# A change to a kernel

A Trainium2 kernel in raw Bass. Each change is traced through the code before it is run; then its result is given, and at the end why.

## The inputs

From the reference program:

~~~python
D_MODEL = 1024
BATCH = 1
SEQ = 512
DEPTH = 2
GRID_W = 64
CTX_LEN = 256
EPS = 1e-6
F32 = jnp.float32
A_HEADS = 4
A_HEAD_DIM = 64
A_WIDTH = A_HEADS * A_HEAD_DIM
A_CHUNK = 128
B_HEADS = 8
B_NOPE = 64
B_ROPE = 32
B_QK = B_NOPE + B_ROPE
B_V = 64
B_WIDTH = B_HEADS * B_V
B_Q_RANK = 256
B_KV_RANK = 128
B_QBLOCK = 128
ROPE_THETA = 10000.0
C_HEADS = 4
C_DK = 64
C_DV = 64
C_KWIDTH = C_HEADS * C_DK
C_WIDTH = C_HEADS * C_DV
C_CHUNK = 64
D_MIX = A_WIDTH + B_WIDTH + C_WIDTH
IN_SPLITS = (A_WIDTH, A_WIDTH, B_Q_RANK, B_KV_RANK, B_ROPE, C_KWIDTH, C_KWIDTH, C_KWIDTH, C_WIDTH, C_WIDTH)
D_IN = sum(IN_SPLITS)
SPLIT_IDX = tuple(sum(IN_SPLITS[:i + 1]) for i in range(len(IN_SPLITS) - 1))
P_HEADS = 8
P_KEY_DIM = 256
P_N_KEYS = 128
P_N_EXPERTS = P_N_KEYS * P_N_KEYS
P_TOPK = 16
P_TOKEN_BLOCK = 128
kernel_name = 'hybrid_dit_gmlp_mla_hgrn2_peer'
_drawn_inputs = setup_inputs
def setup_inputs(seed: int = 0) -> dict:
    key = jax.random.key(seed)
    ks = jax.random.split(key, 26)
    def nrm(k, shape, scale=1.0):
        return jax.random.normal(k, shape, dtype=F32) * scale
    def gain(k, shape):
        return 1.0 + 0.02 * jax.random.normal(k, shape, dtype=F32)
    return {
        'x': nrm(ks[0], (BATCH, SEQ, D_MODEL)),
        'c': nrm(ks[1], (BATCH, D_MODEL)),
        'ctx': nrm(ks[2], (BATCH, CTX_LEN, D_MODEL)),
        'c_ctx': nrm(ks[3], (D_MODEL,)),
        'ln1_w': gain(ks[4], (DEPTH, D_MODEL)),
        'ln2_w': gain(ks[5], (DEPTH, D_MODEL)),
        'w_mod': nrm(ks[6], (DEPTH, D_MODEL, 6 * D_MODEL), 0.5 * D_MODEL ** -0.5),
        'b_mod': nrm(ks[7], (DEPTH, 6 * D_MODEL), 0.02),
        'w_in': nrm(ks[8], (DEPTH, D_MODEL, D_IN), D_MODEL ** -0.5),
        'w_out': nrm(ks[9], (DEPTH, D_MIX, D_MODEL), D_MIX ** -0.5),
        'a_norm_w': gain(ks[10], (DEPTH, A_WIDTH)),
        'a_w_s': nrm(ks[11], (DEPTH, A_HEADS, A_CHUNK, A_CHUNK), A_CHUNK ** -0.5),
        'a_b_s': gain(ks[12], (DEPTH, A_HEADS, A_CHUNK)),
        'b_q_norm_w': gain(ks[13], (DEPTH, B_Q_RANK)),
        'b_w_uq': nrm(ks[14], (DEPTH, B_Q_RANK, B_HEADS * B_QK), B_Q_RANK ** -0.5),
        'b_kv_norm_w': gain(ks[15], (DEPTH, B_KV_RANK)),
        'b_w_ukv': nrm(ks[16], (DEPTH, B_KV_RANK, B_HEADS * (B_NOPE + B_V)), B_KV_RANK ** -0.5),
        'b_q_head_norm_w': gain(ks[17], (DEPTH, B_QK)),
        'b_k_head_norm_w': gain(ks[18], (DEPTH, B_QK)),
        'c_lb_logits': nrm(ks[19], (DEPTH, 2, C_KWIDTH)),
        'c_out_norm_w': gain(ks[20], (DEPTH, C_DV)),
        'p_w_q': nrm(ks[21], (DEPTH, D_MODEL, P_HEADS * P_KEY_DIM), D_MODEL ** -0.5),
        'p_sub_keys': nrm(ks[22], (DEPTH, P_HEADS, 2, P_N_KEYS, P_KEY_DIM // 2), (P_KEY_DIM // 2) ** -0.5),
        'p_u': nrm(ks[23], (DEPTH, P_N_EXPERTS, D_MODEL), D_MODEL ** -0.5),
        'p_v': nrm(ks[24], (DEPTH, P_N_EXPERTS, D_MODEL), 1.0),
    }
def setup_inputs(seed=0):
    import zlib
    import numpy as np
    out = dict(_drawn_inputs(seed))
    spreads = {}
    factors = {'a_norm_w': 2.968,
     'a_b_s': 3.076,
     'b_q_norm_w': 7.634,
     'b_kv_norm_w': 4.848,
     'b_q_head_norm_w': 7.867,
     'b_k_head_norm_w': 6.51,
     'c_out_norm_w': 3.658}
    for name, (base, spread) in spreads.items():
        noise = np.random.default_rng([zlib.crc32(name.encode()), seed]).standard_normal(out[name].shape)
        drawn = base * np.exp(spread * noise) if base else spread * noise
        out[name] = __import__('jax').numpy.asarray(drawn.astype(out[name].dtype))
    for name, factor in factors.items():
        out[name] = (out[name] * factor).astype(out[name].dtype)
    return out
~~~

## The kernel

This version passes the check below. Parts that the changes do not touch are left out, as marked.

~~~python
from collections import defaultdict
from contextlib import ExitStack
import numpy as np
import concourse.bass as bass
from concourse import mybir
P = 128
DEPTH = 2
D = 1024
KD = D // P
NCTX, NLAT = 256, 512
T = NCTX + NLAT
NTT = T // P
# ... lines 13 to 15 left out
U32 = mybir.dt.uint32
# ... lines 17 to 26 left out
TB = 32
NTB = T // TB
# ... lines 29 to 34 left out
IN_TILES, OUT_TILES, WQ_TILES, EXPERT_TILES = 18, 8, 16, 256
LAYER_TILES = IN_TILES + OUT_TILES + WQ_TILES + EXPERT_TILES
PLAIN_TILES = IN_TILES + OUT_TILES + WQ_TILES
N_TILES = DEPTH * LAYER_TILES
# ... lines 39 to 60 stand in the diff
def route_order(layer):
    whole = [s // P for s, n in GATHERED[layer] if n == P]
    return whole + list(range(DENSE[layer][0] // P, NTT))
def segs_of(layer, context_too):
    return (LAT, CTX) if context_too or layer < DEPTH - 1 else (LAT,)
class Counts:
    def __init__(self):
        self.n = defaultdict(int)
        self.i, self.rate, self.entry = None, {}, {}
    def at(self, sem, count):
        return count if self.i is None else self.i * self.rate[sem] + count
    def upto(self, sem, k=1):
        self.n[sem] += k
        return self.at(sem, self.n[sem])
# ... lines 75 to 77 left out
        self.i, self.rate, self.entry = i, rate, dict(self.n)
    def leave(self, count):
        for sem in list(self.n):
            gained = self.n[sem] - self.entry.get(sem, 0)
            assert not gained or gained == self.rate.get(sem), (sem, gained, self.rate.get(sem))
            self.n[sem] = self.entry.get(sem, 0) + count * gained
        self.i = None
def build_program(nc, mod_pairs, mod_tiles, tiles, x_in, consts, params, bmod, cond, arow, aws, bw, keys, lblog, rope, expert_pairs, rows0, rows1, gates, out):
    sem_ctx = ExitStack()
    def semaphore(name):
        return sem_ctx.enter_context(nc.semaphore(name))
    raw_landed = [semaphore("raw_landed%d" % b) for b in range(RAW)]
    rows_landed = [semaphore("rows_landed%d" % b) for b in range(max(RINGS))]
# ... lines 91 to 93 left out
    dot_done = semaphore("dot_done")
    pick_gated = semaphore("pick_gated")
    pick_moved = semaphore("pick_moved")
# ... lines 97 to 104 stand in the diff
    y_ready = semaphore("y_ready")
    y_full = semaphore("y_full")
    g_stored = (semaphore("g_stored0"), semaphore("g_stored1"))
    g_landed = (semaphore("g_landed0"), semaphore("g_landed1"))
    hi_done = semaphore("hi_done")
    lo_done = semaphore("lo_done")
    tile_passed = semaphore("tile_passed")
# ... lines 112 to 114 left out
    psum_A_free = semaphore("psum_A_free")
# ... lines 116 to 186 left out
    gelu_ready = semaphore("gelu_ready")
    w_ready = semaphore("w_ready")
    out_stored = semaphore("out_stored")
    at = [((nc.sbuf_base + 31) // 32) * 32]
    def place(name, shape, dt=F32, offset=None):
        size = int(np.prod(shape[1:])) * 4
        if offset is None:
            offset = at[0]
            at[0] += (size + 31) // 32 * 32
        return nc.alloc_sbuf_tensor_at(name, shape, dt, offset=offset)
    xT = place("xT", [P, KD, T])
    raw = place("raw", [P, RAW, D])
    SH = at[0]
    split_hi = place("split_hi", [P, SPLIT, KD, P], F32R)
    split_lo = place("split_lo", [P, SPLIT, KD, P], F32R)
    HB = at[0]
    h_hi = place("h_hi", [P, KD, T], F32R)
    h_lo = place("h_lo", [P, KD, T], F32R)
# ... lines 205 to 217 left out
    def in_r(name, offset, shape, dt=F32):
        assert offset + int(np.prod(shape[1:])) * 4 <= nc.sbuf_usable_end - RB, name
        return place(name, shape, dt, RB + offset)
# ... lines 221 to 284 left out
    si = in_r("si", 23552, [P, NTT, WQ_TILES, TOPK], U32)
# ... lines 286 to 290 left out
    code = in_r("code", 38400, [P, 4, PH * TOPK], U32)
    best = in_r("best", 53248, [P, PH, TOPK])
    best_i = in_r("best_i", 53760, [P, PH, TOPK], U32)
    ab_i = in_r("ab_i", 54272, [P, 2, PH * TOPK], U32)
    ab_f = in_r("ab_f", 55296, [P, 2, PH * TOPK])
    sel = in_r("sel", 56320, [P, 3, P])
# ... lines 297 to 320 stand in the diff
    EX0 = [n + WQ_TILES for n in WQ0]
    uq = w_uq[:, 0:2048].rearrange("p (k n) -> p k n", k=2)
# ... lines 323 to 328 left out
    def pick(l, u):
        j = u // PICKS
        return j, u - j * PICKS == 0
    def tile_row(n):
        l, t = divmod(n, LAYER_TILES)
        assert t < PLAIN_TILES
        return l * PLAIN_TILES + t
    block = sem_ctx.enter_context(nc.Block())
# ... lines 337 to 341 left out
    def _(pe):
        seen = Counts()
        tile_n = [0]
        passed = [0]
        def mm(out_, lhsT, rhs, start, stop, last=False):
            ins = nc.tensor.matmul(out_, lhsT, rhs, start=start, stop=stop)
            if passed[0] and not last:
                ins.then_inc(tile_passed, passed[0])
                passed[0] = 0
            return ins
        def next_tile():
            n = tile_n[0]
            tile_n[0] += 1
            pe.wait_ge(hi_done, seen.upto(hi_done))
            pe.wait_ge(lo_done, seen.upto(lo_done))
            return n % SPLIT
        def three(out_, a_hi, a_lo, b_hi, b_lo, start, stop):
            mm(out_, a_hi, b_hi, start, False)
            mm(out_, a_hi, b_lo, False, False)
            return mm(out_, a_lo, b_hi, False, stop, last=stop)
# ... lines 362 to 372 left out
        def token_tile(segs):
# ... lines 374 to 376 left out
            for b, (s, n, _) in enumerate(segs):
                for t in range(n // P):
                    tok = slice(s + t * P, s + (t + 1) * P)
# ... lines 380 to 384 left out
        def sum_rows(segs, matrix, src, steps=1, rows=P):
            f = seen.bank(psum_A_free)
            pe.wait_ge(psum_A_free, seen.upto(psum_A_free, 2))
            for b, (s, n, _) in enumerate(segs):
                for k in range(steps):
                    ins = mm(psA[0:rows, f + b, 0:n], matrix, src(k)[:, s:s + n], k == 0, k == steps - 1,
                             last=k == steps - 1)
# ... lines 392 to 402 left out
        def norm(l, which):
# ... lines 404 to 406 left out
            for k in range(KD):
                pe.wait_ge(sq_ready, seen.upto(sq_ready))
                for b, (s, n, _) in enumerate(segs):
                    ins = mm(psA[:, f + b, 0:n], ones, sq[:, k % 2, s:s + n], k == 0, k == KD - 1,
                             last=b == len(segs) - 1)
# ... lines 412 to 424 left out
                    feature_tile("A", both if t in (4, 5) or 8 <= t < 12 else own)
# ... lines 426 to 442 left out
        def hgrn(l):
# ... lines 444 to 461 left out
            for i in range(NTT - 1):
                f = seen.bank(psum_V_free)
                pe.wait_ge(psum_V_free, seen.upto(psum_V_free, 2))
                for d in range(2):
                    c = (chunk_f, chunk_b)[d][i]
                    for t in range(2):
                        dt = 2 * d + t
                        ins = mm(psV[:, f, dt * P:(dt + 1) * P], khT[:, c, dt], ci[:, c, t * P:(t + 1) * P],
                                 True, True, last=dt == 3)
# ... lines 471 to 473 left out
            def scores(u):
# ... lines 475 to 479 left out
                for hd in range(2):
                    r = slice(64 * hd, 64 * hd + 64)
                    for half in range(2):
# ... lines 483 to 488 left out
                        ins = mm(psV[hs, f + hd, 448:512], lvl[r, 0, 0, hs], lvl[r, 1, 0, other], True, True,
                                 last=hd == 1 and half == 1)
                ins.then_inc(psum_V_full, 2)
            def output(u, fo):
                hp, s, tt, end = units[u]
                t = tt - s // P
                own_tokens = slice(tt * P, (tt + 1) * P)
                o_ = psA[:, fo, t * P:(t + 1) * P]
# ... lines 497 to 501 left out
                for hd in range(2):
                    h = 2 * hp + hd
                    for half in range(2):
                        hs = slice(64 * half, 64 * half + 64)
                        for far in range(2):
                            c0 = t * P + 64 * (half ^ far)
# ... lines 508 to 533 left out
        def attention(l):
# ... lines 535 to 584 left out
            def values(h, u, s, n, q, fo):
                pe.wait_ge(pt_ready, seen.upto(pt_ready))
                nt = NTT if s else NCTX // P
                end = (q + 1) * P == n
# ... lines 589 to 635 left out
                feature_tile("V", segs_of(l, False))
        def route(l):
# ... lines 638 to 649 left out
                feature_tile("A", segs)
# ... lines 651 to 653 left out
            for t0, count in GATHERED[l]:
                f = seen.bank(psum_A_free)
                pe.wait_ge(psum_A_free, seen.upto(psum_A_free, 2))
                for p0 in range(0, P, count):
                    for k in range(KD):
                        o_ = psA[p0:p0 + count, f + k // 4, (k % 4) * P:(k % 4 + 1) * P]
# ... lines 660 to 682 left out
            if l == 0:
                modulate(MOD_NEXT - mod_done[0])
                pe.wait_ge(mod_passed, MOD_LATER)
                pe.sem_inc(psum_V_full, 2)
        def build_gates(l):
            tb0, tb1 = gate_blocks(l)
            assert not passed[0]
            with pe.Fori(0, (tb1 - tb0) // 2) as i:
                seen.enter(i, {oh_ready: 2 * GROUPS, oh_first: 2 * GROUPS, psum_A_free: 2 * GROUPS})
                for g in range(2 * GROUPS):
# ... lines 693 to 696 left out
                    for j in range(4):
                        ins = mm(psA[:, f, j * P:(j + 1) * P], onehot[:, g % 4, 1, j], onehot[:, g % 4, 0, j], True, True,
                                 last=True)
                        if j == 1:
                            ins.then_inc(oh_passed, 1)
                    ins.then_inc(psum_A_full, 1)
            seen.leave((tb1 - tb0) // 2)
# ... lines 704 to 762 stand in the diff
                        ins = mm(o_, y_, ident2[:], True, True, last=True)
                ins.then_inc(y_full, 1)
        pe.wait_ge(inputs_landed, seen.upto(inputs_landed, 16 * 13))
        pe.wait_ge(cond_ready, seen.upto(cond_ready))
        pe.sem_inc(oh_passed, 3)
# ... lines 768 to 774 stand in the diff
            in_projection(l)
            pe.wait_ge(proj_ready, seen.upto(proj_ready))
# ... lines 777 to 785 left out
    @block.sync
    def _(sp):
        seen = Counts()
        def load(n, where=None):
            if n >= RAW:
                sp.wait_ge(hi_done, seen.at(hi_done, n - RAW + 1))
                sp.wait_ge(lo_done, seen.at(lo_done, n - RAW + 1))
# ... lines 793 to 807 left out
        def load_pair(n, where):
            sp.wait_ge(hi_done, seen.at(hi_done, n + 2 - RAW))
            sp.wait_ge(lo_done, seen.at(lo_done, n + 2 - RAW))
# ... lines 811 to 820 left out
        def later_modulation(first, count, n0):
            slots = [(n0 + n) % RAW for n in range(RAW)]
            for n, b in enumerate(slots):
                sp.wait_ge(hi_done, n0 - RAW + n + 1)
# ... lines 825 to 840 left out
        done = 0
        for l in range(DEPTH):
# ... lines 843 to 860 left out
            done = EX0[l] + EXPERT_TILES
    @block.gpsimd
    def _(pool):
        seen = Counts()
        for k in range(KD):
            pool.dma_start(xT[:, k, :], x_in[:, k, :]).then_inc(inputs_landed, 16)
# ... lines 867 to 875 left out
        for l in range(DEPTH):
# ... lines 877 to 882 left out
            pool.dma_start(keysT[:], keys[l]).then_inc(keys_landed, 16)
            tb0, tb1 = gate_blocks(l)
# ... lines 885 to 891 stand in the diff
                for g in range(2 * GROUPS):
                    pool.wait_ge(oh_passed, seen.at(oh_passed, base + g - 2 + (2 * GROUPS * steps if last else 0)))
                    pool.wait_ge(pool_chain, seen.upto(pool_chain))
                    if not last:
                        t = i * (2 * TB) + (tb0 * TB + 4 * (g + 1) + 2)
                        nc.gpsimd.tensor_copy(first_key[:, (g + 1) % 4], idxT[:, 0, bass.ds(t, 2)]).then_inc(pool_chain, 1)
                    elif g < 2 * GROUPS - 1:
                        t = (tb1 - 2) * TB + 4 * (g + 1) + 2
# ... lines 900 to 904 left out
            with pool.Fori(0, steps) as i:
                seen.enter(i, {oh_passed: 2 * GROUPS, pool_chain: 2 * GROUPS})
                first_one_hots(i, False)
            seen.leave(steps)
# ... lines 909 to 914 left out
                    .then_inc(g_landed[slot], 16)
            def gather(u):
# ... lines 917 to 933 stand in the diff
                    gather(u)
                pool.wait_ge(w_ready, seen.upto(w_ready, 2))
                if s + 2 < NSUPER:
                    load_gates(s + 2, s % 2)
        pool.wait_ge(x_ready, seen.upto(x_ready, 1 + 2 * DEPTH))
        pool.dma_start(out, xT[:, :, NCTX:T]).then_inc(out_stored, 16)
        pool.wait_ge(out_stored, 16)
    @block.scalar
    def _(act):
        seen = Counts()
        seen.n[psum_A_free] = 4
        A = nc.scalar.activation
        splits = [0]
        def split_to(end):
            while splits[0] < end:
                n = splits[0]
                splits[0] += 1
                if n % LAYER_TILES < PLAIN_TILES or n % 2 == 0:
                    act.wait_ge(raw_landed[n % RAW], seen.upto(raw_landed[n % RAW], 16))
                if n >= SPLIT:
                    act.wait_ge(tile_passed, seen.at(tile_passed, n - SPLIT + 1))
                A(split_hi[:, n % SPLIT].rearrange("p k n -> p (k n)"), raw[:, n % RAW, :], ACT.Copy).then_inc(hi_done, 1)
                act.wait_ge(hi_done, seen.upto(hi_done))
        def pair(f):
            return psA[:, f:f + 2, :].rearrange("p b n -> p (b n)")
        def norm(l, which):
            segs = segs_of(l, which == 0)
            t0 = segs[-1][0]
            for k in range(KD):
                if k >= 2:
                    act.wait_ge(sq_used, seen.upto(sq_used))
                A(sq[:, k % 2, t0:T], xT[:, k, t0:T], ACT.Square).then_inc(sq_ready, 1)
# ... lines 966 to 981 left out
        def copy_pair(f, segs, fn, dst, rows=slice(0, P), src_rows=None, **kw):
# ... lines 983 to 986 left out
        def in_projection(l):
            own = segs_of(l, False)
            both = segs_of(l, True)
            for t in range(IN_TILES):
# ... lines 991 to 1009 left out
                else:
                    dst = (av, ci)[(t - 14) // 2]
                    c0 = (t % 2) * P
# ... lines 1013 to 1073 left out
        def attention(l):
# ... lines 1075 to 1137 left out
            def evacuate(u, nkeys):
                f = seen.bank(psum_A_full)
                act.wait_ge(psum_A_full, seen.upto(psum_A_full, 2))
                A(pts[u % 2][:, 0:nkeys], pair(f)[:, 0:nkeys], ACT.Copy).then_inc(psum_A_free, 2)
                act.wait_ge(psum_A_free, seen.upto(psum_A_free, 2))
                act.sem_inc(pt_ready, 1)
            u = [0]
            def exponent(i):
# ... lines 1146 to 1156 left out
                act.sem_inc(exp_done, 1)
# ... lines 1158 to 1174 left out
        def mix_split():
            for k in range(KD):
                act.wait_ge(mix_lo, seen.upto(mix_lo))
                ins = A(h_hi[:, k, T0[0]:T], mixF[:, k, T0[0]:T], ACT.Copy)
            ins.then_inc(mix_ready, 1)
            act.wait_ge(mix_ready, seen.upto(mix_ready))
        def route(l):
            segs = segs_of(l, False)
            for t in range(WQ_TILES):
                split_to(min(WQ0[l] + t + 3, EX0[l] if l == 0 else EX0[l] + 2))
                f = seen.bank(psum_A_full)
                act.wait_ge(psum_A_full, seen.upto(psum_A_full, 2))
                copy_pair(f, segs, ACT.Copy, q_hp[:, t % 2]).then_inc(psum_A_free, 2)
                act.wait_ge(psum_A_free, seen.upto(psum_A_free, 2))
                act.sem_inc(q_ready, 1)
# ... lines 1190 to 1197 stand in the diff
                act.wait_ge(cand_raw, seen.upto(cand_raw))
                A(best[:], best[:], ACT.Exp).then_inc(cand_exp, 1)
                act.wait_ge(cand_exp, seen.upto(cand_exp))
                if tt < DENSE[l][0] // P:
# ... lines 1202 to 1204 left out
                A(idxT[:, :, tt * P:(tt + 1) * P],
                                psA[:, f, 0:384].rearrange("p (j t) -> p j t", j=3), ACT.Copy).then_inc(psum_A_free, 1)
                act.wait_ge(psum_A_free, seen.upto(psum_A_free, 1))
                act.sem_inc(sel_copied, 1)
            if l == 0:
                for b in range(RAW):
                    seen.n[raw_landed[b]] += 16 * MOD_NEXT // RAW
                split_to(EX0[l] + 2)
        def build_gates(l):
            tb0, tb1 = gate_blocks(l)
            with act.Fori(0, (tb1 - tb0) // 2) as i:
                seen.enter(i, {psum_A_full: 2 * GROUPS, psum_A_free: 2 * GROUPS, g_stored[0]: 16, g_stored[1]: 16})
                for b in range(2):
                    act.wait_ge(g_stored[b], seen.at(g_stored[b], seen.n[g_stored[b]]))
                    seen.n[g_stored[b]] += 16
                    for g in range(GROUPS):
                        f = seen.bank(psum_A_full)
                        act.wait_ge(psum_A_full, seen.upto(psum_A_full, 1))
                        A(g_buf[:, b, :, 4 * g:4 * g + 4],
                                        psA[:, f, :].rearrange("p (t i) -> p i t", t=4), ACT.Copy).then_inc(psum_A_free, 1)
                        act.wait_ge(psum_A_free, seen.upto(psum_A_free, 1))
                    act.sem_inc(gates_full, 1)
            seen.leave((tb1 - tb0) // 2)
        def experts(l):
            n = DENSE[l][1]
            def gelu(c, s):
# ... lines 1231 to 1247 stand in the diff
                    act.wait_ge(act_chain, seen.upto(act_chain))
# ... lines 1249 to 1275 stand in the diff
            act.sem_inc(g_stored[b], 16)
            seen.n[g_stored[b]] = 16
        EPS_COL, EPS96_COL = small[:, 150:151], small[:, 151:152]
# ... lines 1279 to 1302 left out
    def _(dve):
        seen = Counts()
        seen.n[psum_V_free] = 4
        V = nc.vector
        splits = [0]
        def split_one():
# ... lines 1309 to 1312 left out
            if n >= SPLIT:
                dve.wait_ge(tile_passed, seen.at(tile_passed, n - SPLIT + 1))
            dve.wait_ge(hi_done, seen.upto(hi_done))
            V.tensor_tensor(split_lo[:, n % SPLIT].rearrange("p k n -> p (k n)"), raw[:, n % RAW, :],
                            split_hi[:, n % SPLIT].rearrange("p k n -> p (k n)").bitcast(F32), ALU.subtract).then_inc(lo_done, 1)
            dve.wait_ge(lo_done, seen.upto(lo_done))
        def split_to(end):
            while splits[0] < end:
                split_one()
# ... lines 1322 to 1369 left out
        def hgrn(l):
# ... lines 1371 to 1388 left out
            for dt in range(4):
                b4 = cb[:, dt].rearrange("p (c t) -> p c t", t=P)
                end = b4[:, :, P - 1:P] if dt < 2 else b4[:, :, 0:1]
# ... lines 1392 to 1446 left out
            def decayed(u):
                hp, _, tt, _ = units[u]
                lvl = lvls[u % 3]
                c0 = tt * P
# ... lines 1451 to 1470 left out
            def collect(u):
                hp, s, tt, end = units[u]
# ... lines 1473 to 1478 left out
                o_ = mixF[:, 6 + hp, s:s + n]
# ... lines 1480 to 1617 left out
        def route(l):
# ... lines 1619 to 1646 left out
            for tt in route_order(l):
# ... lines 1648 to 1693 left out
                for two in range(2):
# ... lines 1695 to 1700 left out
                    V.tensor_tensor(eq_sum[:, :, 0:8], eq[:, :, 0:8], eq[:, :, 8:16], ALU.add).then_inc(dve_chain, 1)
                    dve.wait_ge(dve_chain, seen.upto(dve_chain))
                    V.tensor_tensor(eq_sum[:, :, 8:12], eq_sum[:, :, 0:4], eq_sum[:, :, 4:8], ALU.add).then_inc(dve_chain, 1)
                    dve.wait_ge(dve_chain, seen.upto(dve_chain))
                    V.tensor_tensor(eq_sum[:, :, 12:14], eq_sum[:, :, 8:10], eq_sum[:, :, 10:12], ALU.add).then_inc(dve_chain, 1)
                    dve.wait_ge(dve_chain, seen.upto(dve_chain))
                    V.tensor_tensor(sel[:, two], eq_sum[:, :, 12], eq_sum[:, :, 13], ALU.add).then_inc(dve_chain, 1)
                    dve.wait_ge(dve_chain, seen.upto(dve_chain))
                dve.wait_ge(cand_exp, seen.upto(cand_exp))
                V.tensor_reduce(small[:, 136:144], best[:], AX.X, ALU.add).then_inc(dve_chain, 1)
# ... lines 1711 to 1714 left out
                if tt in starts:
                    j = starts.index(tt)
                    count = GATHERED[l][j][1]
                    half = slice(0, count)
                    h1 = PH * count // P
                    for part, (i_, g_) in enumerate(((pick_i[half, j * PICKS:j * PICKS + count], pick_g[half, j * PICKS:j * PICKS + count]),
                                                     (spare_i[half], spare_g[half]))[0:P // count]):
                        c0 = slice(part * count, (part + 1) * count)
# ... lines 1723 to 1733 left out
            if l == 0:
                f = seen.bank(psum_V_full)
                dve.wait_ge(psum_V_full, seen.upto(psum_V_full, 2))
                n = slice(MOD_FIRST + MOD_FRONT + MOD_OWN, DEPTH * MOD_TILES)
                V.tensor_tensor(mod[:, n, :], psV[:, f, 0:2 * MOD_NEXT].rearrange("p (n j) -> p n j", j=2),
                                bm[:, n].unsqueeze(2).broadcast_to([P, MOD_NEXT, 2]), ALU.add).then_inc(psum_V_free, 2)
                dve.wait_ge(psum_V_free, seen.upto(psum_V_free, 2))
                for b in range(RAW):
                    seen.n[raw_landed[b]] += 16 * MOD_NEXT // RAW
                split_to(EX0[l] + 2)
# ... lines 1744 to 1750 stand in the diff
                    dve.wait_ge(oh_passed, seen.at(oh_passed, base + g - 2))
                    t = i * (2 * TB) + (tb0 * TB + 4 * g)
# ... lines 1753 to 1758 left out
            seen.leave((tb1 - tb0) // 2)
        def experts(l):
            s0, n = DENSE[l]
            unit = [0]
            share = UNITS[l] // NSUPER
            def product(c, s):
                dve.wait_ge(gelu_ready, 2 + (l * NSUPER + s) * 2 + c + 1)
                if c == 0:
                    dve.wait_ge(g_landed[s % 2], seen.upto(g_landed[s % 2], 16))
                g3 = gel[l][:, c].rearrange("p (b t) -> p b t", t=TB)
# ... lines 1769 to 1794 stand in the diff
                else:
                    dve.wait_ge(row_used, UNIT0[l] + u)
                    ins = V.scalar_tensor_tensor(y_, row, pick_w[:, u:u + 1], y_, ALU.mult, ALU.add)
                ins.then_inc(row_used, 1)
            def row_work(count):
                for _ in range(count):
                    k = unit[0]
                    unit[0] += 1
                    if k == 0:
                        dot(0)
                    elif k % 2 and (k + 1) // 2 < UNITS[l]:
# ... lines 1806 to 1855 stand in the diff
            dve.wait_ge(dve_chain, seen.upto(dve_chain))
        dve.wait_ge(inputs_landed, seen.upto(inputs_landed, 16 * 13))
        V.memset(small[:, 150:151], EPS)
        V.tensor_tensor(ident2[:], ident[:, 0:HALF], ident[:, HALF:P], ALU.add)
# ... lines 1860 to 1863 left out
        V.tensor_tensor(mod[:, 0:MOD_FIRST, :], psV[:, f, 0:2 * MOD_FIRST].rearrange("p (n j) -> p n j", j=2),
                        bm[:, 0:MOD_FIRST].unsqueeze(2).broadcast_to([P, MOD_FIRST, 2]), ALU.add).then_inc(psum_V_free, 4)
        dve.wait_ge(psum_V_free, seen.upto(psum_V_free, 4))
        def norm_scales(l, w):
            name = ("ln1", "ln2")[w]
            scale = mod[:, l * MOD_TILES + w * 24 + 8:l * MOD_TILES + w * 24 + 16, :]
            V.scalar_tensor_tensor(modA[:, l, w], scale, 1.0,
                                   par[:, l, PAR[name]:PAR[name] + 8].unsqueeze(2).broadcast_to([P, KD, 2]),
                                   ALU.add, ALU.mult).then_inc(dve_chain, 1)
# ... lines 1873 to 1878 left out
        dve.sem_inc(mod_ready, 1)
        dve.wait_ge(lb_exp, seen.upto(lb_exp))
        V.tensor_tensor(lb[:, 2, :], lb[:, 3, :], lb[:, 4, :], ALU.add).then_inc(dve_chain, 1)
# ... lines 1882 to 1943 left out
def kernel(x, c, ctx, c_ctx, ln1_w, ln2_w, w_mod, b_mod, w_in, w_out, a_norm_w, a_w_s, a_b_s,
# ... lines 1945 to 1948 left out
    A = np.asarray
# ... lines 1950 to 1959 left out
    tiles = np.empty((DEPTH * PLAIN_TILES, P, D), np.float32)
    expert_pairs = np.empty((DEPTH * EXPERT_TILES // 2, P, 2, D), np.float32)
    at = 0
    def put(block):
        nonlocal at
        tiles[at:at + len(block)] = block
        at += len(block)
    for l in range(DEPTH):
# ... lines 1968 to 1970 left out
        u = p_u[l].reshape(NK, P, KD, P).transpose(0, 3, 2, 1).reshape(NK, P, D)
        v = p_v[l].reshape(NK, P, D)
        block = expert_pairs[l * EXPERT_TILES // 2:(l + 1) * EXPERT_TILES // 2]
# ... lines 1974 to 1981 stand in the diff
    mod_tiles = mods[MOD_FIRST:]
    mod_pairs = mods[:MOD_FIRST].reshape(MOD_FIRST // 2, 2, P, KD, P).transpose(0, 2, 1, 3, 4)
# ... lines 1984 to 2020 left out
~~~

## The check

Each version is built for the chip and then run in the instruction-level simulator with its race detector on. The run must end, and the outputs must be finite and agree with the reference within bounds. A version can fail by a data race, a semaphore race, a deadlock, NaN or inf, wrong values, a read of memory that it has not written, or a refusal by the build. The simulator fills memory that was never written with NaN and refuses most reads of bytes that still belong to an earlier tile. The race detector takes semaphore waits and drains, with what follows from them, as order. Queue order serves between TensorE's matmuls and transposes, except in the row-tile case below; on another engine it does not order a compute instruction's write after an earlier compute instruction's read, whatever the distance. It also counts as data races, when nothing orders them, two engines on one PSUM bank and 32-partition quadrant, reads included; two matmuls from different row tiles of one tiling mode into one bank and quadrant; and two Pool instructions in which different Q7 cores both read or both write the same 16 partitions, the cores being counted from each operand's start partition. A wait on an engine's compute instruction covers its earlier compute instructions. Most reads of SBUF or PSUM bytes last written under another tensor's name are refused, padding included.

## Change 1, to the kernel above

~~~diff
--- before.py
+++ after.py
@@ -39,22 +39,29 @@
 MOD_SLOTS = MOD_FIRST // 2
 NSUPER = NK // 2
 RAW, SPLIT = 4, 4
-RINGS = (4, 6)
+RINGS = (5, 6)
 GROUPS = TB // 4
 PAR = {"ln1": 0, "ln2": 8, "bqn": 16, "bkvn": 18, "qhw": 19, "khw": 20, "qrw": 21, "krw": 22, "conorm": 23}
 NPAR = 24
 HALF = P // 2
-DENSE = ((NCTX, NLAT), (NCTX + P + HALF, NLAT - P - HALF))
-GATHERED = (((0, P), (P, P)), ((NCTX, P), (NCTX + P, HALF)))
+DENSE = ((NCTX + HALF, NLAT - HALF), (NCTX + P + HALF, NLAT - P - HALF))
+GATHERED = (((0, P), (P, P), (NCTX, HALF)), ((NCTX, P), (NCTX + P, HALF)))
 PICKS = PH * TOPK
 UNITS = tuple(sum(PICKS * n // P for _, n in g) for g in GATHERED)
 UNIT0 = (0, UNITS[0])
 PAIRS = ((0, 2, 16, 0), (2, 2, 8, 32), (4, 4, 4, 48), (8, 8, 2, 64))
 NCAND = 80
-RESIDENT = (tuple((2 * q + 1, 0, NLAT, q, 0) for q in range(4)),
-            tuple((k, 0, DENSE[1][1], k, 0) for k in range(6)) +
-            ((6, 0, 192, 0, 320), (6, 192, 320, 1, 320), (7, 0, 192, 2, 320), (7, 192, 320, 3, 320)))
-CYCLED = ((0, 2, 4, 6), ())
+def in_line(n):
+    pieces = []
+    for k in range(KD):
+        a, at_c = 0, k * n
+        while a < n:
+            b = min(n, a + 512 - (at_c + a) % 512)
+            pieces.append((k, a, b, (at_c + a) // 512, (at_c + a) % 512))
+            a = b
+    return tuple(pieces)
+RESIDENT = (in_line(DENSE[0][1]), in_line(DENSE[1][1]))
+U_BANKS = ((0, 0), (0, 3))
 def gate_blocks(layer):
     s, n = DENSE[layer]
     return s // TB, (s + n) // TB
@@ -97,8 +104,6 @@
     residents_added = semaphore("residents_added")
     rope_landed = semaphore("rope_landed")
     u_full = semaphore("u_full")
-    cycled_full = semaphore("cycled_full")
-    cycled_free = semaphore("cycled_free")
     resident_full = semaphore("resident_full")
     product_ready = semaphore("product_ready")
     whi_ready = semaphore("whi_ready")
@@ -297,24 +302,35 @@
     idxT = in_r("idxT", 58112, [P, 3, T])
     onehot = in_r("onehot", 0, [P, 4, 2, 4, P])
     g_buf = in_r("g_buf", 16384, [P, 2, P, TB])
-    pick_i = in_r("pick_i", 67328, [P, 2 * PICKS], U32)
-    pick_g = in_r("pick_g", 68352, [P, 2 * PICKS])
-    pick_w = in_r("pick_w", 69376, [P, 2 * PICKS])
-    spare_i = in_r("spare_i", 70400, [P, HALF], U32)
-    spare_g = in_r("spare_g", 70656, [P, HALF])
-    h_tok = place("h_tok", [P, KD, T], F32, HB)
+    pick_i = in_r("pick_i", 67328, [P, 2 * PICKS + HALF], U32)
+    pick_g = in_r("pick_g", 68608, [P, 2 * PICKS + HALF])
+    pick_w = in_r("pick_w", 69888, [P, 2 * PICKS + HALF])
+    spare_i = in_r("spare_i", 70912, [P, HALF], U32)
+    spare_g = in_r("spare_g", 71168, [P, HALF])
+    h_wide = place("h_wide", [P, 2 * KD, T], F32, HB)
     y_tok = place("y_tok", [P, KD, T], F32, HL)
+    y_last = in_r("y_last", 63232, [P, KD, P])
+    def h_token(j):
+        return h_wide[:, :, NCTX:NCTX + HALF] if j == 2 else h_wide[:, 0:KD, j * P:(j + 1) * P]
+    def as_h(ap, j):
+        return ap.rearrange("p (k t) -> p k t", t=HALF if j == 2 else P)
+    def y_token(j):
+        return y_last[:] if j == 2 else y_tok[:, :, j * P:(j + 1) * P]
     W_hi, W_lo, gel, g_in, rows = [], [], [], [], []
     for l in range(DEPTH):
         n, at_r = DENSE[l][1], 0
-        for bufs, name, shape, dt in ((W_hi, "W_hi", [P, 2, 2, n], F32R), (W_lo, "W_lo", [P, 2, 2, n], F32R),
+        for bufs, name, shape, dt in ((W_hi, "W_hi", [P, 2, n], F32R), (W_lo, "W_lo", [P, 2, n], F32R),
                                       (gel, "gel", [P, 2, n], F32), (g_in, "g_in", [P, 2, n // TB, 2 * TB], F32),
                                       (rows, "rows", [P, RINGS[l], 2 * D], F32)):
             bufs.append(in_r("%s%d" % (name, l), at_r, shape, dt))
             at_r += int(np.prod(shape[1:])) * 4
-        assert at_r <= 67328
+        assert at_r <= (63232, 67328)[l]
     psV = nc.alloc_psum_tensor("psV", [P, 4, 512], F32)
     psA = nc.alloc_psum_tensor("psA", [P, 4, 512], F32)
+    def resident(q):
+        return psV[:, q] if q < 4 else psA[:, q - 3]
+    def y_bank(j, c):
+        return psV[:, 0] if j == 2 else psA[:, 2 * j + c]
     IN0 = [l * LAYER_TILES for l in range(DEPTH)]
     OUT0 = [n + IN_TILES for n in IN0]
     WQ0 = [n + OUT_TILES for n in OUT0]
@@ -704,59 +720,50 @@
         def experts(l):
             s0, n = DENSE[l]
             tok = slice(s0, s0 + n)
-            def apply_u():
-                for c in range(2):
-                    w = next_tile()
-                    pe.wait_ge(gelu_ready, seen.upto(gelu_ready))
-                    for k in range(KD):
-                        ins = three(psA[:, c, 0:n], split_hi[:, w, k], split_lo[:, w, k],
-                                    h_hi[:, k, tok], h_lo[:, k, tok], k == 0, k == KD - 1)
-                    ins.then_inc(u_full, 1)
-                    passed[0] += 1
-            def resident(q):
-                return psV[:, q] if q < 4 else psA[:, q - 2]
-            def apply_v(parity, first=False, end=False):
-                w = [next_tile(), next_tile()]
-                def chunk(out_, k, a, b, start, stop):
-                    for c in range(2):
-                        ins = three(out_, split_hi[:, w[c], k], split_lo[:, w[c], k], W_hi[l][:, parity, c, a:b],
-                                    W_lo[l][:, parity, c, a:b], start and c == 0, stop and c == 1)
-                    return ins
+            def apply_u(c):
+                w = next_tile()
+                done = seen.upto(gelu_ready)
+                pe.wait_ge(gelu_ready, done + 1 if U_BANKS[l][0] == U_BANKS[l][1] else done)
+                for k in range(KD):
+                    ins = three(psA[:, U_BANKS[l][c], 0:n], split_hi[:, w, k], split_lo[:, w, k],
+                                h_hi[:, k, tok], h_lo[:, k, tok], k == 0, k == KD - 1)
+                ins.then_inc(u_full, 1)
+                passed[0] += 1
+            def apply_v(c, first=False, end=False):
+                w = next_tile()
+                pe.wait_ge(w_ready, seen.upto(w_ready))
                 pieces = RESIDENT[l]
                 for i, (k, a, b, q, c0) in enumerate(pieces):
-                    alone = all(p is pieces[i] or p[3] != q for p in pieces)
-                    ins = chunk(resident(q)[:, c0:c0 + b - a], k, a, b, first and c0 == 0, end and (alone or c0 > 0))
-                    if end and i == len(pieces) - 1:
-                        ins.then_inc(resident_full, 1)
-                    if i < len(CYCLED[l]):
-                        pe.wait_ge(cycled_free, seen.upto(cycled_free))
-                        chunk(psA[:, 2 + i % 2, 0:n], CYCLED[l][i], 0, n, True, True).then_inc(cycled_full, 1)
-                passed[0] += 2
+                    closing = all(p[3] != q for p in pieces[i + 1:])
+                    ins = three(resident(q)[:, c0:c0 + b - a], split_hi[:, w, k], split_lo[:, w, k], W_hi[l][:, c, a:b],
+                                W_lo[l][:, c, a:b], first and c0 == 0, end and closing)
+                if end:
+                    ins.then_inc(resident_full, 1)
+                passed[0] += 1
             pe.wait_ge(psum_A_free, seen.n[psum_A_free] + 4)
             pe.wait_ge(psum_V_free, seen.n[psum_V_free] + 4)
-            apply_u()
-            apply_u()
-            pe.wait_ge(w_ready, seen.upto(w_ready, 2))
-            apply_v(0, first=True)
-            rate = {hi_done: 8, lo_done: 8, gelu_ready: 4, cycled_free: 2 * len(CYCLED[l]), w_ready: 4}
-            with pe.Fori(0, (NSUPER - 2) // 2) as i:
+            apply_u(0)
+            apply_u(1)
+            for c in range(2):
+                apply_u(c)
+                apply_v(c, first=c == 0)
+            rate = {hi_done: 4, lo_done: 4, gelu_ready: 2, w_ready: 2}
+            with pe.Fori(0, NSUPER - 2) as i:
                 seen.enter(i, rate)
-                for parity in (1, 0):
-                    apply_u()
-                    pe.wait_ge(w_ready, seen.upto(w_ready, 2))
-                    apply_v(parity)
-            seen.leave((NSUPER - 2) // 2)
+                for c in range(2):
+                    apply_u(c)
+                    apply_v(c)
+            seen.leave(NSUPER - 2)
             tile_n[0] = EX0[l] + EXPERT_TILES - 2
-            pe.wait_ge(w_ready, seen.upto(w_ready, 2))
+            apply_v(0)
             apply_v(1, end=True)
             pe.wait_ge(y_ready, seen.upto(y_ready))
             pe.wait_ge(residents_added, seen.upto(residents_added))
-            pe.wait_ge(cycled_free, seen.n[cycled_free] + 2)
             for j, (_, count) in enumerate(GATHERED[l]):
                 for k in range(KD):
-                    y_ = y_tok[:, k, j * P:(j + 1) * P]
+                    y_ = y_token(j)[:, k]
                     c0 = k * count
-                    o_ = psA[:, 2 * j + c0 // 512, c0 % 512:c0 % 512 + count]
+                    o_ = y_bank(j, c0 // 512)[:, c0 % 512:c0 % 512 + count]
                     if count == P:
                         ins = nc.tensor.transpose(o_, y_, ident)
                     else:
@@ -768,7 +775,6 @@
         pe.sem_inc(psum_V_free, 4)
         pe.sem_inc(psum_A_free, 4)
         pe.sem_inc(gelu_ready, 2)
-        pe.sem_inc(cycled_free, 2)
         modulation()
         for l in range(DEPTH):
             norm(l, 0)
@@ -885,7 +891,7 @@
             pool.wait_ge(sel_copied, seen.upto(sel_copied, NTT - DENSE[l][0] // P))
             if l + 1 < DEPTH:
                 a_weights(l + 1)
-            base = 3 + l * (NLAT // TB) * GROUPS
+            base = 3 + l * (DENSE[0][1] // TB) * GROUPS
             steps = (tb1 - tb0) // 2 - 1
             nc.gpsimd.tensor_copy(first_key[:, 0], idxT[:, 0, tb0 * TB + 2:tb0 * TB + 4]).then_inc(pool_chain, 1)
             def first_one_hots(i, last):
@@ -917,17 +923,18 @@
                 b = u % RINGS[l]
                 if u >= RINGS[l]:
                     pool.wait_ge(row_used, UNIT0[l] + u - RINGS[l] + 1)
-                if u == PICKS and GATHERED[l][1][1] == HALF:
-                    pool.wait_ge(pick_moved, 32)
+                if u == last * PICKS:
+                    pool.wait_ge(pick_moved, 32 * (l + 1))
                 nc.gpsimd.indirect_dma_start(rows[l][:, b, :], None, (rows0, rows1)[l],
                                              bass.IndirectOffsetOnAxis(pick_i[:, u:u + 1], 0))\
                     .then_inc(rows_landed[b], 16)
             load_gates(0, 0)
             load_gates(1, 1)
             pool.wait_ge(picked, seen.upto(picked, len(GATHERED[l])))
-            if GATHERED[l][1][1] == HALF:
-                pool.dma_start(pick_i[HALF:P, PICKS:PICKS + HALF], spare_i[0:HALF]).then_inc(pick_moved, 16)
-                pool.dma_start(pick_g[HALF:P, PICKS:PICKS + HALF], spare_g[0:HALF]).then_inc(pick_moved, 16)
+            last = len(GATHERED[l]) - 1
+            cols = slice(last * PICKS, last * PICKS + HALF)
+            pool.dma_start(pick_i[HALF:P, cols], spare_i[0:HALF]).then_inc(pick_moved, 16)
+            pool.dma_start(pick_g[HALF:P, cols], spare_g[0:HALF]).then_inc(pick_moved, 16)
             share = UNITS[l] // NSUPER
             for s in range(NSUPER):
                 for u in range(s * share, (s + 1) * share):
@@ -1190,8 +1197,7 @@
             for j in range(len(GATHERED[l])):
                 f = seen.bank(psum_A_full)
                 act.wait_ge(psum_A_full, seen.upto(psum_A_full, 2))
-                A(h_tok[:, :, j * P:(j + 1) * P], psA[:, f:f + 2, :].rearrange("p b (k t) -> p (b k) t", t=P),
-                  ACT.Copy).then_inc(psum_A_free, 2)
+                A(h_token(j), as_h(psA[:, f:f + 2, :].rearrange("p b n -> p (b n)"), j), ACT.Copy).then_inc(psum_A_free, 2)
                 act.wait_ge(psum_A_free, seen.upto(psum_A_free, 2))
             act.sem_inc(htok_ready, 1)
             for tt in route_order(l):
@@ -1231,17 +1237,19 @@
                 act.wait_ge(u_full, seen.upto(u_full))
                 if s:
                     act.wait_ge(w_ready, (l * NSUPER + s - 1) * 2 + c + 1)
-                A(gel[l][:, c], psA[:, c, 0:n], ACT.Gelu).then_inc(gelu_ready, 1)
+                A(gel[l][:, c], psA[:, U_BANKS[l][c], 0:n], ACT.Gelu).then_inc(gelu_ready, 1)
             def high(c, s):
                 act.wait_ge(product_ready, seen.upto(product_ready))
-                A(W_hi[l][:, s % 2, c], gel[l][:, c], ACT.Copy).then_inc(whi_ready, 1)
+                if s:
+                    act.wait_ge(tile_passed, EX0[l] + 4 * s + 2 * c)
+                A(W_hi[l][:, c], gel[l][:, c], ACT.Copy).then_inc(whi_ready, 1)
             unit = [0]
             def weigh(count):
                 for _ in range(count):
                     u = unit[0]
                     unit[0] += 1
-                    if u == PICKS and GATHERED[l][1][1] == HALF:
-                        act.wait_ge(pick_moved, 32)
+                    if u == (len(GATHERED[l]) - 1) * PICKS:
+                        act.wait_ge(pick_moved, 32 * (l + 1))
                     w = pick_w[:, u:u + 1]
                     act.wait_ge(dot_done, UNIT0[l] + u + 1)
                     A(w, w, ACT.Gelu).then_inc(act_chain, 1)
@@ -1249,27 +1257,24 @@
                     A(w, w, ACT.Copy, scale=pick_g[:, u:u + 1]).then_inc(pick_gated, 1)
             for b in range(2):
                 act.wait_ge(g_stored[b], seen.at(g_stored[b], seen.n[g_stored[b]]))
-            gelu(0, 0)
-            high(0, 0)
-            gelu(1, 0)
+            end = EX0[l] + EXPERT_TILES
+            share = UNITS[l] // NSUPER
             split_to(EX0[l] + 4)
+            for c in range(2):
+                gelu(c, 0)
+                split_to(EX0[l] + 5 + c)
+                high(c, 0)
             for s in range(NSUPER):
-                base = splits[0]
-                share = UNITS[l] // NSUPER
-                high(1, s)
-                split_to(min(base + 1, EX0[l] + EXPERT_TILES))
-                weigh(1)
-                split_to(min(base + 2, EX0[l] + EXPERT_TILES))
-                if s + 1 < NSUPER:
-                    gelu(0, s + 1)
-                    high(0, s + 1)
-                weigh(1)
-                if s + 1 < NSUPER:
-                    gelu(1, s + 1)
-                split_to(min(base + 3, EX0[l] + EXPERT_TILES))
-                weigh(1)
-                split_to(min(base + 4, EX0[l] + EXPERT_TILES))
-                weigh(share - 3)
+                base = EX0[l] + 4 * s + 6
+                for c in range(2):
+                    if s + 1 < NSUPER:
+                        gelu(c, s + 1)
+                    split_to(min(base + 2 * c + 1, end))
+                    weigh(1)
+                    split_to(min(base + 2 * c + 2, end))
+                    if s + 1 < NSUPER:
+                        high(c, s + 1)
+                    weigh((share - 1) // 2 if c == 0 else share - 2 - (share - 1) // 2)
             assert unit[0] == UNITS[l]
             split_to(min(EX0[l] + EXPERT_TILES + 2, N_TILES))
         for b in range(2):
@@ -1744,7 +1749,7 @@
             dve.wait_ge(sel_copied, seen.upto(sel_copied))
         def build_gates(l):
             tb0, tb1 = gate_blocks(l)
-            base = 3 + l * (NLAT // TB) * GROUPS
+            base = 3 + l * (DENSE[0][1] // TB) * GROUPS
             with dve.Fori(0, (tb1 - tb0) // 2) as i:
                 seen.enter(i, {oh_passed: 2 * GROUPS})
                 for g in range(2 * GROUPS):
@@ -1769,26 +1774,21 @@
                 V.tensor_tensor(g3, g3, g_in[l][:, s % 2, :, c * TB:(c + 1) * TB], ALU.mult).then_inc(product_ready, 1)
             def low(c, s):
                 dve.wait_ge(whi_ready, seen.upto(whi_ready))
-                V.tensor_tensor(W_lo[l][:, s % 2, c], gel[l][:, c], W_hi[l][:, s % 2, c].bitcast(F32),
+                V.tensor_tensor(W_lo[l][:, c], gel[l][:, c], W_hi[l][:, c].bitcast(F32),
                                 ALU.subtract).then_inc(w_ready, 1)
             def add_chunk(ps, k, a, b):
                 return V.scalar_tensor_tensor(xT[:, k, s0 + a:s0 + b], ps, mod[:, l * 48 + 40 + k, 0:1],
                                               xT[:, k, s0 + a:s0 + b], ALU.mult, ALU.add)
-            def add_cycled(q):
-                if q < len(CYCLED[l]):
-                    dve.wait_ge(cycled_full, seen.upto(cycled_full))
-                    add_chunk(psA[:, 2 + q % 2, 0:n], CYCLED[l][q], 0, n).then_inc(cycled_free, 1)
             def dot(u):
                 j, _ = pick(l, u)
                 b = u % RINGS[l]
-                h_ = h_tok[:, :, j * P:(j + 1) * P]
-                row = rows[l][:, b, 0:D].rearrange("p (k t) -> p k t", t=P)
+                row = as_h(rows[l][:, b, 0:D], j)
                 dve.wait_ge(rows_landed[b], seen.upto(rows_landed[b], 16))
-                V.tensor_tensor_reduce(row, row, h_, 1.0, 0.0, ALU.mult, ALU.add, pick_w[:, u:u + 1]).then_inc(dot_done, 1)
+                V.tensor_tensor_reduce(row, row, h_token(j), 1.0, 0.0, ALU.mult, ALU.add, pick_w[:, u:u + 1]).then_inc(dot_done, 1)
             def accumulate(u):
                 j, first = pick(l, u)
                 row = rows[l][:, u % RINGS[l], D:2 * D].rearrange("p (k t) -> p k t", t=P)
-                y_ = y_tok[:, :, j * P:(j + 1) * P]
+                y_ = y_token(j)
                 dve.wait_ge(pick_gated, UNIT0[l] + u + 1)
                 if first:
                     ins = V.tensor_scalar(y_, row, pick_w[:, u:u + 1], None, ALU.mult)
@@ -1806,50 +1806,39 @@
                         dot((k + 1) // 2)
                     elif k < 2 * UNITS[l]:
                         accumulate(k // 2 - 1 if k % 2 == 0 else UNITS[l] - 1)
-            four = share == 4
+            end = EX0[l] + EXPERT_TILES
             dve.wait_ge(htok_ready, seen.upto(htok_ready))
-            product(0, 0)
-            low(0, 0)
             split_to(EX0[l] + 4)
+            for c in range(2):
+                product(c, 0)
+                split_to(EX0[l] + 5 + c)
+                low(c, 0)
             for s in range(NSUPER):
-                base = splits[0]
-                product(1, s)
-                row_work(1)
-                low(1, s)
-                split_to(min(base + 1, EX0[l] + EXPERT_TILES))
-                row_work(1 if four else 0)
-                split_to(min(base + 2, EX0[l] + EXPERT_TILES))
-                if s + 1 < NSUPER:
-                    product(0, s + 1)
-                row_work(1)
-                if s + 1 < NSUPER:
-                    low(0, s + 1)
-                row_work(1)
-                add_cycled(0)
-                row_work(1 if four else 0)
-                add_cycled(1)
-                split_to(min(base + 3, EX0[l] + EXPERT_TILES))
-                row_work(1)
-                add_cycled(2)
-                row_work(1)
-                split_to(min(base + 4, EX0[l] + EXPERT_TILES))
-                row_work(1)
-                add_cycled(3)
+                base = EX0[l] + 4 * s + 6
+                for c in range(2):
+                    if s + 1 < NSUPER:
+                        product(c, s + 1)
+                    row_work(1)
+                    split_to(min(base + 2 * c + 1, end))
+                    row_work(share - 2)
+                    split_to(min(base + 2 * c + 2, end))
+                    if s + 1 < NSUPER:
+                        low(c, s + 1)
+                    row_work(1)
             assert unit[0] == 2 * UNITS[l]
             split_to(min(EX0[l] + EXPERT_TILES + 2, N_TILES))
             dve.wait_ge(row_used, UNIT0[l] + UNITS[l])
             dve.sem_inc(y_ready, 1)
-            dve.wait_ge(cycled_free, 2 + NSUPER * sum(len(c) for c in CYCLED[0:l + 1]))
             dve.wait_ge(resident_full, seen.upto(resident_full))
             for k, a, b, q, c0 in RESIDENT[l]:
-                ins = add_chunk((psV[:, q] if q < 4 else psA[:, q - 2])[:, c0:c0 + b - a], k, a, b)
+                ins = add_chunk(resident(q)[:, c0:c0 + b - a], k, a, b)
             ins.then_inc(residents_added, 1)
             for j, (t0, count) in enumerate(GATHERED[l]):
                 dve.wait_ge(y_full, seen.upto(y_full))
                 which = 0 if t0 >= NCTX else 1
                 for k in range(KD):
                     c0 = k * count
-                    ins = V.scalar_tensor_tensor(xT[:, k, t0:t0 + count], psA[:, 2 * j + c0 // 512, c0 % 512:c0 % 512 + count],
+                    ins = V.scalar_tensor_tensor(xT[:, k, t0:t0 + count], y_bank(j, c0 // 512)[:, c0 % 512:c0 % 512 + count],
                                                  mod[:, l * 48 + 40 + k, which:which + 1], xT[:, k, t0:t0 + count],
                                                  ALU.mult, ALU.add)
             ins.then_inc(dve_chain, 1)
@@ -1974,8 +1963,9 @@
         u2 = u.reshape(NSUPER, 2, P, D).transpose(0, 2, 1, 3)
         v2 = v.reshape(NSUPER, 2, P, D).transpose(0, 2, 1, 3)
         block[0] = u2[0]
-        block[1:-1:2] = u2[1:]
-        block[2:-1:2] = v2[:-1]
+        for i in range(2):
+            block[1 + i:-1:2, :, 0] = u2[1:, :, i]
+            block[1 + i:-1:2, :, 1] = v2[:-1, :, i]
         block[-1] = v2[-1]
     assert at == DEPTH * PLAIN_TILES
     mods = np.concatenate([tiles_of(w_mod[l]) for l in range(DEPTH)])
~~~

### Trace

1. The hunks in order.
 - Constants: `RINGS` (5, 6). `DENSE[0]` = (320, 448). `GATHERED[0]` gains (256, 64). `RESIDENT` comes from `in_line`, `CYCLED` goes, and `U_BANKS` appears.
 - Semaphores: `cycled_full` and `cycled_free` are removed.
 - SBUF: `pick_*` widen to 320 columns, the spares move, and `h_wide`, `y_last` and single-buffered `W_hi/W_lo` appear.
 - PE: U and V tiles alternate.
 - Pool and DVE: `base`, `pick_moved` and `last` change.
 - ACT: the h copy, the `high` wait and the expert order change.
 - DVE: the expert order and the y reads change. Host: expert pairs are re-interleaved.

2. Bytes.
 - Layer 0: W_hi, W_lo and gel are 3584 each, g_in is 2·14·64·4 = 7168, rows is 5·8192 = 40960. The sum is 58880, under 63232.
 - Layer 1: 3·2560 + 5120 + 49152 = 61952, under 67328.
 - `y_last` spans 63232..67328, the tail of `idxT` (58112 + 9216 = 67328). `pick_i` ends at 68608, `pick_g` at 69888, `pick_w` at 71168.
 - `spare_i` at 70912..71168 lies on `pick_w` columns 256..319. `spare_g` ends at 71424, where the old end was 70912. `RB` is left out, so the total cannot be formed; the end of this group moves up by 512 bytes.

3. Does the `spare_i`/`pick_w` overlap race? `dot(256)` is the first write of those columns. It waits on `rows_landed` from `gather(256)`, which runs after `if u == last * PICKS: pool.wait_ge(pick_moved, 32 * (l + 1))`. The move out of `spare_i` has therefore landed. In layer 1 only 192 columns of `pick_w` are used, and `spare_i` is rewritten under its own name before its DMA. Waiting for all 32 (then 64) covers both DMAs on one semaphore, as the Trainium skill's DMA page asks for a full count.

4. Does `y_last` trample live `idxT`? Its first write is `accumulate(256)`, about fifty supers into experts. Gate building has finished by then, since U tiles follow it on PE. Pool's reads precede its gathers. Layer 1 rewrites `idxT` before reading it.

5. `h_wide` is [P, 16, 768] over `h_hi` and `h_lo`. `h_token(2)` uses tokens 256:320 of all 16 rows; dense matmuls read `h_hi/h_lo` from token 320. `y_tok` takes columns 0:256 only. PE transposes its sources in order j = 0, 1, 2, and ACT copies j after its `psum_A_full`; destinations 0:128, 128:256 and 256:320 never hit a source still to be read. The 1024 contiguous PSUM values view as 16×64, and `as_h` views the row the same way, so feature order agrees. Both partition halves are filled by `for p0 in range(0, P, count)`.

6. Bank rotation: three pairs, then four singles (tt 2..5), then 16·7 = 112. `f` stays even for pairs.

7. Gates: blocks 10..23 make 7 trips and 112 increments of `oh_passed`. `base` for layer 1 is 3 + 14·8 = 115, which matches. The SP store loop is left out.

8. Residents.
 - For n = 448 the pieces are (0,0,448,q0,c0), (1,0,64,q0,448), (1,64,448,q1,0), (2,0,128,q1,384) and so on, 3584 columns in q0..6. That is psV 0..3 and psA 1..3; U sits in psA 0.
 - For n = 320 there are 2560 columns in q0..4, so psA 1, with U in 0 and 3. Nothing overlaps.
 - Does a later `start` clear a partial sum? Only c0 == 0 starts, and it is issued first in its bank. Later pieces find bits clear and overwrite, the idiom the Trainium skill's PSUM page allows for disjoint columns. The second slice accumulates.

9. Tile order: U0, U1, then [U, V, U, V] 1 + 62 times, then V, V: 2 + 252 + 2 = 256. On the host, `block[1 + i:-1:2]` has 63 entries for each i, pairing `u2[1:]` with `v2[:-1]`, which matches. The rates 4, 4, 2, 2 match the gains. One pending `passed` enters and leaves the loop.

10. One U bank in layer 0: U number n waits for `gelu_ready` n + 2, and the initial 2 plus n gelus gives exactly that. Layer 1 waits n + 1 beyond 128, which covers bank reuse two U tiles later.

11. Single W buffers. V(c, s-1) is tile EX0 + 4s - 1 + 2c, so passed means EX0 + 4s + 2c, exactly what `high` waits for. `W_lo` is written after `whi_ready`, so it inherits that. DVE's earlier read of `W_hi` is covered because `high` also waits on `product_ready`, issued after that `low`. `gel` is protected by the `w_ready` wait in `gelu`.

12. Deadlock at the start? `split_to(EX0 + 4)` needs passed EX0, flushed before the gates, as the assert checks. Split EX0+4 needs the first matmul of U1(0), which in layer 0 needs gelu(0,0); ACT issued it. Split EX0+5 needs U0(1), hence gelu(1,0), also issued.

13. Middle trip s. Split 4s+6 needs V0(s) begun, so low(0,s), done a trip earlier. Split 4s+7 and high(0,s+1) need U1(s+1) begun: tile split, gelu(0,s+1) issued. Split 4s+8 needs V1(s) begun, so low(1,s), done. Split 4s+9 and high(1,s+1) need U0(s+2) begun, with gelu(1,s+1) issued. At s = 62, high(1,63) waits for EX0+254, raised by V0(63)'s first matmul; that needs low(0,63), earlier in the trip.

14. Row work, share 5.
 - DVE in trip s runs acc(5s-1), dot(5s+1), acc(5s), dot(5s+2), low(0), acc(5s+1), then dot(5s+3), acc(5s+2), dot(5s+4), acc(5s+3), low(1), dot(5s+5).
 - ACT weighs 5s before high(0), then 5s+1 and 5s+2, then 5s+3 before high(1), then 5s+4. Each weigh has its dot before the DVE's next block on it, and each acc has its weigh.
 - Share 3 gives weighs 1, 1, 1, 0 and also closes.
 - Counts are 5·64 = 320 and 3·64 = 192.

15. Rings: gather(5s+4) needs acc(5s-1), first in trip s. gather(5s+5) needs acc(5s), before dot(5s+5). Pool's `w_ready` for s is met by low(1,s), in trip s-1. Gates for s+1 are loaded after gather(5s-1), which needs acc(5s-6), so product(0,s+1) is not starved.

16. Ending: `resident_full` rides on a matmul with `last` true, so it carries no second increment. Transposes wait on `residents_added`, so psV 0 and psA 0..3 are free. For j = 2 the eight 64-column blocks fill psV 0 exactly, and DVE reads it after its `y_full`. The removed cycled waits have no users left.

17. Weighing: no printed fault was found. The riskiest access is the single-buffered `W_hi` write, closed by `act.wait_ge(tile_passed, EX0[l] + 4 * s + 2 * c)`. Next is `spare_i` under `pick_w`, closed by the `pick_moved` wait. What remains is unseen: whether the end of the `pick`/`spare` group, 512 bytes higher, is free, and the left-out gate store and load lines. The forecast is a pass.

Verdict before the run: it passes the check (chance of passing: 83 in 100).

### Result

The version passed the check. It also gave the right result on a Trainium2 chip.

## Why change 1 passed

A near version failed with a data race:

~~~text
RaceCondition: Single-core race (core 0)
WRITE(W_hi0_140) without proper synchronization with prior op READ(W_hi0_140) which is PE instruction #13387, but this WRITE is only synchronized with PE instructions through #13354.
Prior Instruction I-5946 :  PE Matmult out=[dt.float32@psA_set+1024:[[2048, 128], [1, 128]]] in=[dt.float32r@W_hi0_140_set+768:[[896, 128], [1, 128]], dt.float32r@split_lo_52_set+3712:[[4096, 128], [1, 128]]] start_tensor_calc=False stop_tensor_calc=False tile_size=(128, 128) tile_position=(0, 0) 
[cut]
~~~

From that version to this one:

~~~diff
--- before.py
+++ after.py
@@ -1241,4 +1241,6 @@
             def high(c, s):
                 act.wait_ge(product_ready, seen.upto(product_ready))
+                if s:
+                    act.wait_ge(tile_passed, EX0[l] + 4 * s + 2 * c)
                 A(W_hi[l][:, c], gel[l][:, c], ACT.Copy).then_inc(whi_ready, 1)
             unit = [0]
~~~

`W_hi[l][:, c]` now has one slot, so `high(c, s)` overwrites what `apply_v(c)` of s-1 reads. With EX0 = `EX0[l]`, that read is tile EX0+4s-1+2c. The next tile's first matmul brings `tile_passed` to EX0+4s+2c, exactly the count in `act.wait_ge(tile_passed, EX0[l] + 4 * s + 2 * c)`.

The near version lacks this wait. Recounted, the preceding `split_to` usually gives the same count, since its last split waits for `n - SPLIT + 1`. The `min(..., end)` cap breaks this once in each layer. Before `high(1, 63)`, splitting stops at EX0+255, which waits only for EX0+252, while EX0+254 is needed. The likely pair is therefore V1(62), tile EX0+253, against `high(1, 63)`; the message does not print the trip.

Its operands fit. `W_hi0` offset 768 is c = 1, column 320. `split_lo` offset 3712 is slot 3, k = 5. `psA` offset 1024 is bank 2, `resident(5)`. That is the eleventh piece of 14. Eleven pieces of three matmuls make 33, the distance from #13354 to #13387, so the known order likely ends with U1(63), reached through `u_full`.

The deciding rule, a write needing a wait that covers the other engine's earlier read, comes from the message and the stated check.

The trace in hindsight. The forecast was right. Step 11 decided it: it matched V(c, s-1), "tile EX0 + 4s - 1 + 2c", with the count in `high`. Step 13 took the one trip where that wait is indispensable, EX0+254, and showed that it can be met. Step 13 names the same tile for a split and for the `high` after it, but the trace does not draw from this that the `split_to` waits already give the same order except before `high(1, 63)`. The pass settles the doubts left open in steps 2, 7 and 17: the end of the `pick`/`spare` group, 512 bytes higher, fits, and the left-out gate store and load lines work with the new shapes. Those were the only places that the trace itself marked as resting on lines not printed; step 6 also rests on the bank rotation, whose code is left out.

To carry over. When a double-buffered operand becomes single-buffered, match each overwrite with a wait that covers the other engine's last read. Recount the last trip separately, where a `min` cap can drop an order that prefetch waits gave by accident.
